# A change to a kernel

A Trainium2 kernel in raw Bass. Each change is traced through the code before it is run; then its result is given, and at the end why.

## The inputs

From the reference program:

~~~python
D_MODEL = 1024
BATCH = 1
SEQ = 256
DEPTH = 1
ATT_WIDTH = D_MODEL // 2
ATT_HEAD_DIM = 64
ATT_HEADS = ATT_WIDTH // ATT_HEAD_DIM
MOBA_BLOCK = 256
MOBA_TOPK = 3
MOBA_QCHUNK = 64
SSM_WIDTH = D_MODEL // 2
SSM_GROUP = 16
SSM_GROUPS = SSM_WIDTH // SSM_GROUP
SSM_STATE = 64
IN_WIDTH = 3 * ATT_WIDTH + SSM_WIDTH + 2 * D_MODEL
MEM_LEN = 256
XATTN_HEADS = 4
XATTN_HEAD_DIM = D_MODEL // 8
XATTN_WIDTH = XATTN_HEADS * XATTN_HEAD_DIM
N_EXPERTS = 32
EXPERT_TOPK = 4
D_FF = D_MODEL
SWIGLU_LIMIT = 7.0
SWIGLU_ALPHA = 1.702
MOE_BLOCK = 256
RMS_EPS = 1e-6
NEG_INF = -1e30
kernel_name = "hybrid_moba_s5_xattn_moe_layer"
~~~

The reference program's inputs, by name, type and shape:

~~~text
x: float32 [1, 256, 1024]
mem: float32 [1, 256, 1024]
g_mix: float32 [1, 1024]
w_in: float32 [1, 1024, 4096]
a_re: float32 [1, 32, 64]
a_im: float32 [1, 32, 64]
log_dt: float32 [1, 32]
b_re: float32 [1, 32, 64, 16]
b_im: float32 [1, 32, 64, 16]
c_re: float32 [1, 32, 16, 64]
c_im: float32 [1, 32, 16, 64]
d_skip: float32 [1, 32, 16]
w_glu: float32 [1, 512, 2048]
w_proj_a: float32 [1, 512, 1024]
w_out: float32 [1, 1024, 1024]
g_xattn: float32 [1, 1024]
g_mem: float32 [1, 1024]
w_xq: float32 [1, 1024, 512]
w_xkv: float32 [1, 1024, 1024]
w_xo: float32 [1, 512, 1024]
g_moe: float32 [1, 1024]
w_router: float32 [1, 1024, 32]
b_router: float32 [1, 32]
w_gu: float32 [1, 32, 1024, 2048]
b_gu: float32 [1, 32, 2048]
w_dn: float32 [1, 32, 1024, 1024]
b_dn: float32 [1, 32, 1024]
g_final: float32 [1024]
~~~

## The kernel

This version passes the check below. Parts that the changes do not touch are left out, as marked.

~~~python
from contextlib import ExitStack
import concourse.bass as bass
from concourse import mybir
F32 = mybir.dt.float32
I32 = mybir.dt.int32
U32 = mybir.dt.uint32
ALU = mybir.AluOpType
ACT = mybir.ActivationFunctionType
AX = mybir.AxisListType.X
P = 128
D = 1024
S = 256
TT = S // P
KD = D // P
HEADS, DH = 8, 64
XH, XDH = 4, 128
G, NS, GC = 32, 64, 16
PAIRS = G // 2
QG = 4
E, TOPK, FF = 32, 4, 1024
SLOTS = 64
ROUNDS = S // SLOTS
HALF = 512
EPS = 1e-6
NEG = -1e30
LIMIT, ALPHA = 7.0, 1.702
ROUND = 12582912.0
TWO_PI = 6.2831850
OFF = 16384.0
FW = 6
SLOT = 2048
STEPS = PAIRS + 2
MM = 4
R_ARE, R_LDT, R_DSK, R_AIM, R_GAIN = 0, 32, 48, 64, 80
N_ROWS = R_GAIN + 4 * KD
def dense_weights():
    order = [("w_in", "cols", 1536 + 256 * i) for i in range(2)]
    order += [("w_in", "cols", 256 * i) for i in range(6)]
    order += [("w_in", "cols", 2048 + 256 * i) for i in range(8)]
    order += [("w_proj_a", "wide", 512 * i) for i in range(2)]
    order += [("w_glu", "wide", c) for c in (0, 1024, 512, 1536)]
    order += [("w_out", "rows", 2 * i) for i in range(4)]
    order += [("w_xkv", "cols", 256 * i) for i in range(2)]
    order += [("w_xq", "cols", 256 * i) for i in range(2)]
    order += [("w_xkv", "cols", 512 + 256 * i) for i in range(2)]
    order += [("w_xo", "rows", 2 * i) for i in range(2)]
    return order
def last_units():
    out = [("u", 1), ("u", 3), ("q", 1), ("q", 3), ("k", 1), ("k", 3), ("v", 0, 1), ("v", 1, 1)]
    out += [("z", c) for c in range(1, PAIRS, 2)]
    out += [("ya", 3), ("ya", 7), ("zb", 3), ("zg", 3), ("zb", 7), ("zg", 7)]
    out += [None, None, None, ("out", 1, 1), ("xk", 1), ("xk", 3), ("xq", 1), ("xq", 3), ("xv", 0, 1), ("xv", 1, 1)]
    return out + [None, ("xo", 1, 1)]
def units():
    def tiles(name, t):
        return [((name, t, kq), "dve") for kq in range(2)]
# ... lines 57 to 86 left out
def build_layer(nc, x, mem, g_mix, w_in, a_re, a_im, log_dt, b_re, b_im, c_re, c_im, d_skip, w_glu, w_proj_a,
# ... lines 88 to 97 left out
    with ExitStack() as ctx:
        sem_names = {}
        def sem(name):
            sem_names[name] = ctx.enter_context(nc.semaphore(name))
            return sem_names[name]
# ... lines 103 to 105 left out
        arena = ctx.enter_context(nc.sbuf_tensor("arena", [P, total], F32))
        def at(start, n):
            return arena[:, start:start + n]
        def take(n):
            top[0] += n
            assert top[0] <= total, top[0]
            return top[0] - n
        ring0 = take(KD * 2 * FF + (FF // P) * D)
        gu_ring = [at(ring0 + k * 2 * FF, 2 * FF) for k in range(KD)]
        dn_ring = [at(ring0 + KD * 2 * FF + k * D, D) for k in range(FF // P)]
# ... lines 116 to 145 left out
        front0 = take(FW * SLOT)
        front = [at(front0 + s * SLOT, SLOT) for s in range(FW)]
        h_base = take(TT * D)
# ... lines 149 to 152 left out
        nT_base = take(KD * S)
# ... lines 154 to 159 left out
        merged_base = take(KD * S)
        mergedT = at(merged_base, KD * S).rearrange("p (k s) -> p k s", k=KD)
        junk = at(merged_base, TT * D).rearrange("p (t n) -> p t n", t=TT)
        n2T = at(merged_base, KD * S).rearrange("p (k s) -> p k s", k=KD)
        xp = at(merged_base, 2048).rearrange("p (b t s) -> p b t s", b=4, t=TT)
        gfin = at(merged_base, D)
        ct_base = take(3 * PAIRS * 32)
        Ct = at(ct_base, 3 * PAIRS * 32).rearrange("p (w j m) -> p w j m", w=3, j=PAIRS)
        router = at(ct_base, KD * E).rearrange("p (k e) -> p k e", k=KD)
        bdn = at(ct_base + 256, D)
        ident = at(take(P), P)
        ones = at(take(P), P)
        tri = at(take(P), P)
        mask = at(take(384), 384)
        sc = at(take(768), 768).rearrange("p (b n) -> p b n", b=2)
        scT = at(take(384), 384)
        yskip = at(take(S), S)
        gtmp = at(take(S), S)
        cols = at(take(N_ROWS), N_ROWS)
        rows_base = take(P)
        rows = at(rows_base, P)
        ldt = at(take(2), 2)
        par = at(take(14 * 16), 14 * 16).rearrange("p (n j) -> p n j", n=14)
        iota16 = at(take(16), 16)
        slot_no = at(take(2 * SLOTS), 2 * SLOTS)
        exp_no = at(rows_base, E)
        stat = at(take(64), 64)
# ... lines 187 to 189 left out
        gate_w = at(take(2 * 33), 2 * 33).rearrange("p (t e) -> p t e", t=TT)
        pos = at(take(2 * 33), 2 * 33).rearrange("p (t e) -> p t e", t=TT)
        top8 = at(take(16), 16).rearrange("p (t e) -> p t e", t=TT)
        topi = ctx.enter_context(nc.sbuf_tensor("topi", [P, TT, 8], U32))
        topf = at(take(16), 16).rearrange("p (t e) -> p t e", t=TT)
        brt = at(take(E), E)
        rounds_i = ctx.enter_context(nc.sbuf_tensor("rounds_i", [P, 1], I32))
        f0 = [front0]
        def moe(n):
            f0[0] += n
            assert f0[0] <= front0 + FW * SLOT
            return at(f0[0] - n, n)
        xeT = [moe(KD * SLOTS).rearrange("p (k s) -> p k s", k=KD) for _ in range(2)]
        pick = [moe(TT * SLOTS).rearrange("p (t s) -> p t s", t=TT) for _ in range(2)]
        spread = [moe(TT * 2 * SLOTS).rearrange("p (t s) -> p t s", t=TT) for _ in range(2)]
        spreadT = [moe(TT * P).rearrange("p (t s) -> p t s", t=TT) for _ in range(2)]
        gate_c, up_c, gate_t, gated, hid = [moe(HALF) for _ in range(5)]
        hidT = moe(HALF).rearrange("p (b s) -> p b s", b=4)
        y_sb = [moe(HALF) for _ in range(2)]
        bias_row = moe(2 * FF)
        GT = moe(S)
        psum = ctx.enter_context(nc.psum_tensor("psum", [P, 8, HALF], F32))
        BU, Y, DN = 4, 6, 7
        own_bank = {("logits", 0): BU, ("logits", 1): BU + 1, ("pos",): DN, ("GT",): BU}
        x_in = [sem(f"x_in{t}") for t in range(TT)]
        mem_in, rows_in, b_in, c_in = sem("mem_in"), sem("rows_in"), sem("b_in"), sem("c_in")
# ... lines 216 to 238 left out
        xmax_s, xprob_s = sem("xmax_s"), sem("xprob_s")
        rt1, rt2, chosen_s, rounds_s, GT_s = sem("rt1"), sem("rt2"), sem("chosen_s"), sem("rounds_s"), sem("GT_s")
        gu_in = [sem(f"gu_in{k}") for k in range(KD)]
        dn_in = [sem(f"dn_in{k}") for k in range(FF // P)]
        bias_in = sem("bias_in")
        bias_used, gu_used, dn_used = sem("bias_used"), sem("gu_used"), sem("dn_used")
        pick_s, gather_s, xe_s = sem("pick_s"), sem("gather_s"), sem("xe_s")
        gu_read, gate_cs, tanh_s, hid_s = sem("gu_read"), sem("gate_cs"), sem("tanh_s"), sem("hid_s")
        hidT_ps, hidT_s, spT_ps, spT_s, y_ready = sem("hidT_ps"), sem("hidT_s"), sem("spT_ps"), sem("spT_s"), sem("y_ready")
        acc_s, outd, outn = sem("acc_s"), sem("outd"), sem("outn")
        y_zero = sem("y_zero")
        block = ctx.enter_context(nc.Block())
        def bank_of(u):
            return own_bank.get(u, number[u] % MM)
        def arrived(eng, n):
            eng.wait_ge(w_in_s[n % FW], 16 * (n // FW + 1))
        def ready(eng, u):
            eng.wait_ge(mm, number[u] + 1)
        def evacuated(eng, u):
            eng.wait_ge(unit_read[reader[u]], rank[u] + 1)
        def later_rounds(eng, body):
            eng.wait_ge(rounds_s, 1)
            n = eng.value_load(rounds_i[0:1, 0:1], min_val=1, max_val=ROUNDS)
            with eng.Fori(1, ROUNDS) as r:
                with eng.If(n > r):
                    body(r)
            return n
        def expert_loads(sp, i, e, first):
            gu = w_gu[0].rearrange("e (k p) n -> (e k) p n", p=P)
            dn = w_dn[0].rearrange("e (k p) n -> (e k) p n", p=P)
            if not first:
                sp.wait_ge(bias_used, i)
                sp.dma_start(bias_row[0:1, :], b_gu[0, bass.ds(e, 1), :]).then_inc(bias_in, 16)
            for k in range(KD):
                if first:
                    sp.dma_start(gu_ring[k], gu[k]).then_inc(gu_in[k], 16)
                else:
                    sp.wait_ge(gu_used, (i - 1) * KD + k + 1)
                    sp.dma_start(gu_ring[k], gu[bass.ds(e * KD + k, 1)].rearrange("a p n -> p (a n)")).then_inc(gu_in[k], 16)
            for k in range(FF // P):
                if first:
                    sp.dma_start(dn_ring[k], dn[k]).then_inc(dn_in[k], 16)
                else:
                    sp.wait_ge(dn_used, (i - 1) * (FF // P) + k + 1)
                    sp.dma_start(dn_ring[k], dn[bass.ds(e * (FF // P) + k, 1)].rearrange("a p n -> p (a n)")).then_inc(dn_in[k], 16)
        @block.sync
        def _(sp):
            for t in range(TT):
                sp.dma_start(h[:, t, :], x[0, t * P:(t + 1) * P, :]).then_inc(x_in[t], 16)
            def load(n):
                name, cut, c = order[n]
                if n >= FW:
                    if last_user[n - FW] is None:
                        sp.wait_ge(rows_used, last_user[:n - FW + 1].count(None))
                    else:
                        ready(sp, last_user[n - FW])
                w, dst = weights[name], front[n % FW]
                if cut == "rows":
                    sp.dma_start(dst.rearrange("p (k n) -> p k n", k=2),
                                 w.rearrange("(k p) n -> p k n", p=P)[:, c:c + 2, :]).then_inc(w_in_s[n % FW], 16)
                else:
                    k = 8 if cut == "cols" else 4
                    sp.dma_start(dst.rearrange("p (k n) -> p k n", k=k),
                                 w.rearrange("(k p) n -> p k n", p=P)[:, :, c:c + SLOT // k]).then_inc(w_in_s[n % FW], 16)
            load(0)
            sp.wait_ge(cleared, 1)
# ... lines 305 to 327 left out
            for n in range(FW, len(order)):
                load(n)
            sp.wait_ge(merged_s, KD)
            expert_loads(sp, 0, 0, True)
            sp.dma_start(router, w_router[0].rearrange("(k p) e -> p k e", p=P)).then_inc(router_in, 16)
            sp.dma_start(bdn[0:E, :], b_dn[0]).then_inc(router_in, 16)
            sp.dma_start(brt[0:1, :], b_router).then_inc(router_in, 16)
            ready(sp, ("xo", TT - 1, 1))
            sp.dma_start(bias_row[0:1, :], b_gu[0, 0:1, :]).then_inc(bias_in, 16)
            sp.dma_start(gfin, g_final.partition_broadcast(P)).then_inc(gfin_in, 16)
            with sp.Fori(1, E) as e:
                expert_loads(sp, e, e, False)
            def again(r):
                with sp.Fori(0, E) as e:
                    expert_loads(sp, r * E + e, e, False)
            later_rounds(sp, again)
            for t in range(TT):
                for hf in range(2):
                    cs = slice(hf * HALF, (hf + 1) * HALF)
                    sp.wait_ge(outd, 2 * t + hf + 1)
                    sp.dma_start(out[0, t * P:(t + 1) * P, cs], h[:, t, cs]).then_inc(outn, 16)
            sp.wait_ge(outn, 16 * TT * 2)
        @block.gpsimd
        def _(pool):
            gp = nc.gpsimd
            gp.memset(rows, 0.0).then_inc(cleared, 1)
            gp.memset(stat, 0.0).then_inc(cleared, 1)
            gp.memset(at(p_base, 1024), 0.0).then_inc(cleared, 1)
            gp.memset(ident, 0.0)
            gp.memset(ones, 1.0)
            gp.memset(mask, 0.0)
            gp.memset(at(ct_base, 3 * PAIRS * 32), 0.0)
            gp.iota(iota16, [[1, 16]], base=0, channel_multiplier=0, allow_small_or_imprecise_dtypes=True)
            gp.iota(slot_no, [[0, 2], [1, SLOTS]], base=0, channel_multiplier=0, allow_small_or_imprecise_dtypes=True)
            pool.drain()
            gp.memset(stat[:, 32:34], -0.5)
            gp.affine_select(out=ident, in_=ident, compare_op=ALU.not_equal, fill=1.0, base=0,
                             pattern=[[-1, P]], channel_multiplier=1)
            gp.affine_select(out=tri, in_=ones, compare_op=ALU.is_gt, fill=0.0, base=0,
                             pattern=[[1, P]], channel_multiplier=-1)
            for c in (0, 256):
                gp.affine_select(out=mask[:, c:c + P], in_=mask[:, c:c + P], compare_op=ALU.is_ge, fill=NEG, base=0,
                                 pattern=[[-1, P]], channel_multiplier=1)
            pool.drain()
            gp.memset(stat[:, 34:35], 0.0).then_inc(consts, 1)
            def root(n):
                for t in range(TT):
                    pool.wait_ge(ms, 2 * n + t - 1)
                    gp.tensor_tensor(stat[:, 4 + t:5 + t], stat[:, 2 + t:3 + t], stat[:, 32:33], ALU.pow).then_inc(rstd_s, 1)
            root(1)
            root(2)
            for j in range(PAIRS):
                pool.wait_ge(state_s, j + 1)
                pool.wait_ge(turn_s, j // 4 + 1)
                if j >= 4:
                    pool.wait_ge(y_s, j // 4)
                else:
                    evacuated(pool, ("C", 1))
                for w in range(2):
                    last = gp.tensor_tensor(prod[:, j % 4, w], state[:, j % 2],
                                            turns[:, j, w, :].unsqueeze(1).broadcast_to((P, 2, S)), ALU.mult)
                last.then_inc(prod_s, 1)
            gp.iota(exp_no, [[1, E]], base=0, channel_multiplier=0, allow_small_or_imprecise_dtypes=True)
            root(3)
            root(4)
            pool.drain()
            gp.memset(stat[:, 35:36], 0.0).then_inc(consts, 1)
            root(5)
        @block.scalar
        def _(act):
            sa = nc.scalar
            def squares(t, src, scratch):
                sa.activation(scratch, src, ACT.Square, accum_out=stat[:, t:t + 1]).then_inc(sq, 1)
            act.wait_ge(cleared, 2)
            sa.activation(stat[:, 42:43], stat[:, 43:44], ACT.Square)
            for t in range(TT):
                act.wait_ge(x_in[t], 16)
                squares(t, h[:, t, :], junk[:, t, :])
            def evacuate(u, dst, scale=1.0, func=ACT.Copy, part=slice(0, P)):
                ready(act, u)
                sa.activation(dst, psum[part, bank_of(u), 0:dst.free_size()], func, scale=scale).then_inc(unit_read["act"], 1)
            act.wait_ge(par_s, 1)
            sa.activation(par[:, 3], cols[:, R_LDT:R_LDT + 16], ACT.Tanh, scale=1.0 / 16).then_inc(apar_s, 1)
            act.wait_ge(par_s, 2)
            sa.activation(par[:, 5], par[:, 4], ACT.Tanh, scale=0.5).then_inc(apar_s, 1)
            act.wait_ge(par_s, 3)
            for w in range(2):
                last = sa.activation(par[:, 8 + w], par[:, 6 + w], ACT.Sin, scale=TWO_PI)
            sa.activation(par[:, 10], par[:, 13], ACT.Sin, scale=TWO_PI / 2).then_inc(apar_s, 1)
            def turn(g):
                act.wait_ge(ang_s, g + 1)
                t = turns[:, 4 * g:4 * g + 4].rearrange("p j c s -> p (j c s)")
                sa.activation(t, t, ACT.Sin, scale=TWO_PI).then_inc(turn_s, 1)
            for c in range(4):
                evacuate(("u", c), uT[:, c, :])
# ... lines 423 to 435 left out
            def exps(hd):
                act.wait_ge(smax_s, hd + 1)
                b = sc[:, hd % 2]
                sa.activation(b[:, 0:P], b[:, 0:P], ACT.Exp, bias=stat[:, 12:13] if hd % 2 == 0 else stat[:, 14:15],
                              accum_out=stat[:, 16 + 2 * (hd % 2):17 + 2 * (hd % 2)])
                sa.activation(b[:, P:384], b[:, P:384], ACT.Exp, bias=stat[:, 13:14] if hd % 2 == 0 else stat[:, 15:16],
                              accum_out=stat[:, 17 + 2 * (hd % 2):18 + 2 * (hd % 2)]).then_inc(exp_s, 1)
            def gelu_act(q):
                act.wait_ge(gl1, q + 1)
                sa.activation(gtmp, yskip, ACT.Square).then_inc(gl2, 1)
                act.wait_ge(gl3, q + 1)
                sa.activation(gtmp, gtmp, ACT.Tanh, scale=0.7978845608028654).then_inc(gl2, 1)
            for j in range(STEPS):
                if j % 2 == 0 and j < PAIRS:
# ... lines 450 to 486 left out
            def xT(hd):
                evacuate(("XT", hd), xpT[:, hd].rearrange("p m s -> p (m s)"))
# ... lines 489 to 496 left out
            for t in range(TT):
                act.wait_ge(rt1, t + 1)
                last = sa.activation(gate_w[:, t, 0:E], logit[:, t, :], ACT.Exp, bias=stat[:, 36 + t:37 + t])
            last.then_inc(rt2, 1)
            act.wait_ge(y_zero, 1)
            sa.activation(stat[:, 40:41], stat[:, 34:35], ACT.Copy).then_inc(y_ready, 1)
            def expert(i, b):
                act.wait_ge(gate_cs, i + 1)
                sa.activation(gate_t, gate_c, ACT.Tanh, scale=ALPHA / 2).then_inc(tanh_s, 1)
                act.wait_ge(hidT_ps, i + 1)
                sa.activation(hidT.rearrange("p b s -> p (b s)"), psum[:, DN, :], ACT.Copy, scale=0.5).then_inc(hidT_s, 1)
                act.wait_ge(spT_ps, i + 1)
                sa.activation(spreadT[b].rearrange("p t s -> p (t s)"), psum[:, 6, 0:TT * P], ACT.Copy).then_inc(spT_s, 1)
                act.wait_ge(dn_used, (i + 1) * KD)
                sa.activation(y_sb[b], psum[:, DN, :], ACT.Copy).then_inc(y_ready, 1)
            def sweep(r):
                with act.Fori(0, E // 2) as e2:
                    for b in range(2):
                        expert(r * E + e2 * 2 + b, b)
# ... lines 516 to 521 left out
        def _(dve):
# ... lines 523 to 525 left out
            def mean_square(n, t):
                dve.wait_ge(sq, 2 * n + t - 1)
                ve.tensor_scalar(stat[:, 2 + t:3 + t], stat[:, t:t + 1], 1.0 / D, EPS, ALU.mult, ALU.add).then_inc(ms, 1)
            def normalise(n, t, src):
                dve.wait_ge(rstd_s, 2 * n + t - 1)
                ve.tensor_scalar(xn[:, t, :], src[:, t, :], stat[:, 4 + t:5 + t], None, ALU.mult).then_inc(xn_s, 1)
            def transposed(name, g, t, dst):
                for kq in range(2):
                    u = (name, t, kq)
                    ready(dve, u)
                    o = R_GAIN + g * KD + 4 * kq
                    ve.tensor_tensor(dst[:, 4 * kq:4 * kq + 4, t * P:(t + 1) * P],
                                     psum[:, bank_of(u), :].rearrange("p (k s) -> p k s", k=4),
                                     cols[:, o:o + 4].unsqueeze(2).broadcast_to((P, 4, P)), ALU.mult).then_inc(read, 1)
            dve.wait_ge(rows_in, 8 * 16)
            dve.wait_ge(consts, 1)
            ve.tensor_copy(rows[R_LDT:R_LDT + PAIRS, :].rearrange("j (two p) -> j two p", two=2),
                           ldt[R_LDT:R_LDT + PAIRS, :].unsqueeze(2).broadcast_to((PAIRS, 2, NS))).then_inc(ldt_rows, 1)
            for t in range(TT):
                mean_square(1, t)
# ... lines 546 to 555 left out
            def one_over_ratio(dst, t, tmp):
                ve.tensor_scalar(tmp, t, -1.0, 1.0, ALU.mult, ALU.add)
                fence()
                ve.reciprocal(tmp, tmp)
                fence()
                ve.scalar_tensor_tensor(dst, t, 1.0, tmp, ALU.add, ALU.mult)
                fence()
# ... lines 563 to 567 left out
            fence()
            ve.tensor_tensor(frac, cols[:, R_AIM:R_AIM + 16], dt, ALU.mult).then_inc(par_s, 1)
            fence()
            ve.tensor_scalar(frac, frac, 1.0 / 6.283185307179586, None, ALU.mult)
            fence()
            def reduce(dst, src, tmp, add=0.0):
                ve.tensor_scalar(dst, src, 1.0, add, ALU.mult, ALU.add)
                fence()
                ve.tensor_scalar(tmp, dst, ROUND, ROUND, ALU.add, ALU.subtract)
                fence()
                ve.tensor_tensor(dst, dst, tmp, ALU.subtract)
                fence()
# ... lines 580 to 658 left out
            for g in range(4):
# ... lines 660 to 667 left out
                fence()
                ve.tensor_tensor(four, four, whole, ALU.subtract).then_inc(ang_s, 1)
            for t in range(TT):
                mean_square(2, t)
            for t in range(TT):
                normalise(2, t, xn)
            def scan(j):
# ... lines 675 to 678 left out
                ve.tensor_tensor(m_cos, bu, turns[:, j, 0, :].unsqueeze(1).broadcast_to((P, 2, S)), ALU.mult)
                ve.tensor_tensor(m_sin, bu, turns[:, j, 1, :].unsqueeze(1).broadcast_to((P, 2, S)), ALU.mult).then_inc(bu_read, 1)
                fence()
                ve.tensor_tensor(drive[:, 0], m_cos[:, 0], m_sin[:, 1], ALU.add)
# ... lines 683 to 690 left out
            def softmax_head(hd):
# ... lines 692 to 694 left out
                if hd >= 2:
                    dve.wait_ge(mm, number[("T", hd - 2)] + 1)
                ve.scalar_tensor_tensor(b, psum[:, bank_of(u), 0:384], DH ** -0.5, mask, ALU.mult, ALU.add).then_inc(read, 1)
                fence()
                o = 12 + 2 * (hd % 2)
# ... lines 700 to 703 left out
            def normalise_head(hd):
                dve.wait_ge(exp_s, hd + 1)
                b = sc[:, hd % 2]
                o = 16 + 2 * (hd % 2)
                ve.reciprocal(stat[:, 10:12], stat[:, o:o + 2])
                fence()
                ve.tensor_scalar(b[:, 0:P], b[:, 0:P], stat[:, 10:11], None, ALU.mult)
                ve.tensor_scalar(b[:, P:384], b[:, P:384], stat[:, 11:12], None, ALU.mult).then_inc(prob_s, 1)
            def gelu_dve(q):
                dve.wait_ge(y_s, q + 1)
                if q:
                    fence()
                ve.scalar_tensor_tensor(yskip, uT[:, q, :], cols[:, R_DSK + q:R_DSK + q + 1], psum[:, Y, 0:S],
                                        ALU.mult, ALU.add).then_inc(gl1, 1)
                dve.wait_ge(gl2, 2 * q + 1)
                ve.tensor_scalar(gtmp, gtmp, 0.044715, 1.0, ALU.mult, ALU.add)
                fence()
                ve.tensor_tensor(gtmp, gtmp, yskip, ALU.mult).then_inc(gl3, 1)
                dve.wait_ge(gl2, 2 * q + 2)
                ve.scalar_tensor_tensor(geluT[:, q, :], gtmp, 1.0, yskip, ALU.add, ALU.mult).then_inc(gelu_s, 1)
# ... lines 724 to 755 left out
            def residual_norm(name, n, first_tile):
                for t in range(TT):
                    for hf in range(2):
                        u = (name, t, hf)
                        ready(dve, u)
                        cs = slice(hf * HALF, (hf + 1) * HALF)
                        ve.tensor_tensor(h[:, t, cs], h[:, t, cs], psum[:, bank_of(u), :], ALU.add).then_inc(read, 1)
                    if t:
                        transposed(*first_tile)
                    mean_square(n, t)
                    normalise(n, t, h)
# ... lines 767 to 778 left out
                for t in range(TT):
                    last = ve.tensor_scalar(xp[:, hd, t, :], xp[:, hd, t, :], xstat[:, 24 + 2 * hd + t:25 + 2 * hd + t], None, ALU.mult)
                last.then_inc(xprob_s, 1)
            residual_norm("xo", 4, ("n3T", 3, 0, nT))
            ve.memset(y_sb[0], 0.0).then_inc(gu_read, 1)
            ve.memset(y_sb[1], 0.0)
            transposed("n3T", 3, 1, nT)
            ve.memset(spreadT[0], 0.0)
            ve.memset(spreadT[1], 0.0).then_inc(y_zero, 1)
            dve.wait_ge(consts, 2)
            for t in range(TT):
                u = ("logits", t)
                ready(dve, u)
                ve.tensor_copy(logit[:, t, :], psum[:, bank_of(u), 0:E]).then_inc(read, 1)
# ... lines 793 to 816 left out
            fence()
            ve.tensor_copy(gate_w[:, :, E:E + 1], gate_w[:, :, 0:1]).then_inc(rt1, 1)
            u = ("pos",)
            ready(dve, u)
# ... lines 821 to 833 left out
            ready(dve, u)
            ve.tensor_copy(GT[0:E, :], psum[0:E, bank_of(u), 0:S]).then_inc(GT_s, 1)
            fence()
            gain_e = cols[:, R_GAIN + 3 * KD:R_GAIN + 4 * KD].unsqueeze(2).broadcast_to((P, KD, SLOTS))
            def one_hots(col, b):
                for t in range(TT):
                    ve.tensor_scalar(pick[b][:, t, :], slot_no[:, 0:SLOTS], pos[:, t, col], None, ALU.is_equal)
                for t in range(TT):
                    last = ve.tensor_scalar(spread[b][:, t, :], slot_no, pos[:, t, col], gate_w[:, t, col],
                                            ALU.is_equal, ALU.mult)
                last.then_inc(pick_s, 1)
            def gathered(i, b):
                dve.wait_ge(gather_s, i + 1)
                ve.tensor_tensor(xeT[b], psum[:, 6, :].rearrange("p (k s) -> p k s", k=KD), gain_e, ALU.mult).then_inc(xe_s, 1)
            one_hots(slice(0, 1), 0)
            gathered(0, 0)
            def expert(i, e, b):
                dve.wait_ge(gu_used, i * KD + 1)
                one_hots(bass.ds(e + 1, 1), 1 - b)
                gathered(i + 1, 1 - b)
                dve.wait_ge(gu_used, (i + 1) * KD)
                ve.tensor_scalar(gate_c, psum[:, 4, :], LIMIT, None, ALU.min).then_inc(gate_cs, 1)
                ve.tensor_scalar(up_c, psum[:, 5, :], LIMIT, -LIMIT, ALU.min, ALU.max).then_inc(gu_read, 1)
                fence()
                ve.scalar_tensor_tensor(gated, up_c, 1.0, gate_c, ALU.add, ALU.mult)
                fence()
                dve.wait_ge(tanh_s, i + 1)
                ve.scalar_tensor_tensor(hid, gate_t, 1.0, gated, ALU.add, ALU.mult).then_inc(hid_s, 1)
            def sweep(r):
                with dve.Fori(0, E // 2) as e2:
                    for b in range(2):
                        expert(r * E + e2 * 2 + b, e2 * 2 + b, b)
            def later(r):
                fence()
                ve.tensor_scalar(pos, pos, float(SLOTS), None, ALU.subtract)
                fence()
                sweep(r)
# ... lines 871 to 882 left out
        def _(pe):
            te = nc.tensor
            done_blocks = [0]
            def open_unit(u):
                if number[u] >= MM:
                    evacuated(pe, plan[number[u] - MM][0])
                return psum[:, bank_of(u), :]
            def transposes(name, n_norm, t):
                for kq in range(2):
                    ps = open_unit((name, t, kq))
                    pe.wait_ge(xn_s, 2 * n_norm + t - 1)
                    for k in range(4):
                        last = te.transpose(ps[:, k * P:(k + 1) * P], xn[:, t, (4 * kq + k) * P:(4 * kq + k + 1) * P], ident)
                    last.then_inc(mm, 1)
            def next_block():
                n = done_blocks[0]
                done_blocks[0] += 1
                arrived(pe, n)
                return front[n % FW]
            def column_unit(u, w, c, rhs, kn):
                ps = open_unit(u)
                for k in range(kn):
                    last = te.matmul(ps[:, 0:S], w[:, k, c * P:(c + 1) * P], rhs[:, k, :], start=(k == 0), stop=(k == kn - 1))
                last.then_inc(mm, 1)
            pe.wait_ge(consts, 1)
            ps = open_unit(("rows",))
            pe.wait_ge(ldt_rows, 1)
            te.transpose(ps[:, 0:N_ROWS], rows[0:N_ROWS, :], ident[0:N_ROWS, 0:N_ROWS]).then_inc(mm, 1)
            for t in range(TT):
                transposes("nT", 1, t)
# ... lines 913 to 942 left out
            def drive_in(j):
                if j >= 2:
                    pe.wait_ge(bu_read, j - 1)
                if j % 4 == 0:
                    evacuated(pe, ("u", j // 4))
                o = 32 * (j % 4)
                for w in range(2):
                    last = te.matmul(psum[:, BU + j % 2, w * S:(w + 1) * S], Bd[o:o + 32, w, j // 4, :],
                                     uT[o:o + 32, j // 4, :], start=True, stop=True)
                last.then_inc(bu_s, 1)
            def y_out(q):
                pe.wait_ge(prod_s, 4 * (q + 1))
                if q == 0:
                    evacuated(pe, ("C", 1))
                else:
                    pe.wait_ge(gl1, q)
                for n, (w, m, c) in enumerate(((0, 0, 0), (2, 0, 1), (1, 1, 1), (2, 1, 0))):
                    for jj in range(4):
                        last = te.matmul(psum[32 * jj:32 * jj + 32, Y, 0:S], Ct[:, w, 4 * q + jj, :], prod[:, jj, m, c, :],
                                         start=(n == 0), stop=(n == 3))
                last.then_inc(y_s, 1)
            def scores(hd):
                ps = open_unit(("S", hd))
                o, c = DH * (hd % 2), hd // 2
                if hd % 2 == 0:
                    evacuated(pe, ("k", c))
                te.matmul(ps[:, 0:P], qT[o:o + DH, c, 0:P], kT[o:o + DH, c, 0:P], start=True, stop=True)
                te.matmul(ps[:, P:384], qT[o:o + DH, c, P:S], kT[o:o + DH, c, :], start=True, stop=True).then_inc(mm, 1)
            def probs_T(hd):
                ps = open_unit(("T", hd))
                pe.wait_ge(prob_s, hd + 1)
                b = sc[:, hd % 2]
                for n in range(3):
                    last = te.transpose(ps[:, n * P:(n + 1) * P], b[:, n * P:(n + 1) * P], ident)
                last.then_inc(mm, 1)
            def weighted(hd):
                open_unit(("O", hd))
                evacuated(pe, ("T", hd))
                evacuated(pe, ("v", 1, 1))
                o = DH * (hd % 2)
                ps = psum[o:o + DH, bank_of(("O", hd)), :]
                te.matmul(ps[:, 0:S], v_sb[:, 0, hd * DH:(hd + 1) * DH], scT[:, 0:S], start=True, stop=False)
                te.matmul(ps[:, P:S], v_sb[:, 1, hd * DH:(hd + 1) * DH], scT[:, S:384], start=False, stop=True).then_inc(mm, 1)
            for j in range(STEPS):
                if j < PAIRS:
# ... lines 988 to 1059 left out
            def xprobs_T(hd):
                ps = open_unit(("XT", hd))
                pe.wait_ge(xprob_s, hd + 1)
                for m in range(TT):
                    for t in range(TT):
                        last = te.transpose(ps[:, m * S + t * P:m * S + (t + 1) * P], xp[:, hd, t, m * P:(m + 1) * P], ident)
                last.then_inc(mm, 1)
# ... lines 1067 to 1076 left out
            for t in range(TT):
# ... lines 1078 to 1081 left out
                for k in range(KD):
                    te.matmul(ps[:, 0:E], nT[:, k, t * P:(t + 1) * P], router[:, k, :], start=(k == 0), stop=False)
                te.matmul(ps[:, 0:E], ones[0:1, 0:P], brt[0:1, :], start=False, stop=True).then_inc(mm, 1)
            for t in range(TT):
                for hf in range(2):
                    te.matmul(psum[:, 2 * t + hf, :], ident, h[:, t, hf * HALF:(hf + 1) * HALF], start=True, stop=False)
            ps = open_unit(("pos",))
            pe.wait_ge(chosen_s, TT)
            te.matmul(ps[:, 0:E], tri, chosen[:, 0, :], start=True, stop=True)
            te.matmul(ps[:, E:2 * E], ones, chosen[:, 0, :], start=True, stop=False)
            te.matmul(ps[:, E:2 * E], tri, chosen[:, 1, :], start=False, stop=True)
            te.matmul(ps[:, 2 * E:3 * E], ones, chosen[:, 0, :], start=True, stop=False)
            te.matmul(ps[:, 2 * E:3 * E], ones, chosen[:, 1, :], start=False, stop=True).then_inc(mm, 1)
            ps = open_unit(("GT",))
            pe.wait_ge(rt1, TT + 1)
# ... lines 1097 to 1099 left out
            def gather(i, b):
                pe.wait_ge(pick_s, i + 1)
                for k in range(KD):
                    for t in range(TT):
                        last = te.matmul(psum[:, 6, k * SLOTS:(k + 1) * SLOTS], xn[:, t, k * P:(k + 1) * P], pick[b][:, t, :],
                                         start=(t == 0), stop=(t == TT - 1))
                last.then_inc(gather_s, 1)
            gather(0, 0)
            pe.wait_ge(GT_s, 1)
            for t in range(TT):
                for hf in range(2):
                    cs = slice(hf * HALF, (hf + 1) * HALF)
                    te.matmul(psum[:, 2 * t + hf, :], GT[0:E, t * P:(t + 1) * P], bdn[0:E, cs], start=False, stop=False,
                              skip_group_check=True)
            def combine(b, tile, stop=False):
                for hf in range(2):
                    last = te.matmul(psum[:, 2 * tile + hf, :], spreadT[b][hf * SLOTS:(hf + 1) * SLOTS, tile, :],
                                     y_sb[b][hf * SLOTS:(hf + 1) * SLOTS, :], start=False, stop=stop, skip_group_check=not stop)
                return last
            def expert(i, b):
                pe.wait_ge(gu_read, i + 1)
                pe.wait_ge(xe_s, i + 1)
                pe.wait_ge(bias_in, 16 * (i + 1))
                for gu in range(2):
                    for hf in range(2):
                        last = te.matmul(psum[hf * SLOTS:(hf + 1) * SLOTS, 4 + gu, :], ones[0:1, 0:SLOTS],
                                         bias_row[0:1, gu * FF + hf * HALF:gu * FF + (hf + 1) * HALF], start=True, stop=False)
                last.then_inc(bias_used, 1)
                for k in range(KD):
                    pe.wait_ge(gu_in[k], 16 * (i + 1))
                    for gu in range(2):
                        for hf in range(2):
                            last = te.matmul(psum[hf * SLOTS:(hf + 1) * SLOTS, 4 + gu, :], xeT[b][:, k, :],
                                             gu_ring[k][:, gu * FF + hf * HALF:gu * FF + (hf + 1) * HALF],
                                             start=False, stop=(k == KD - 1))
                    last.then_inc(gu_used, 1)
                    if k == 4:
                        pe.wait_ge(y_ready, i + 1)
                        gather(i + 1, 1 - b)
                for t in range(TT):
                    combine(1 - b, t)
                pe.wait_ge(xe_s, i + 2)
                for t in range(TT):
                    last = te.transpose(psum[:, 6, t * P:(t + 1) * P], spread[b][:, t, :], ident)
                last.then_inc(spT_ps, 1)
                pe.wait_ge(hid_s, i + 1)
                for n in range(4):
                    last = te.transpose(psum[:, DN, n * P:(n + 1) * P], hid[:, n * P:(n + 1) * P], ident)
                last.then_inc(hidT_ps, 1)
                pe.wait_ge(hidT_s, i + 1)
                for k in range(FF // P):
                    pe.wait_ge(dn_in[k], 16 * (i + 1))
                    n, c = k % 4, k // 4
                    for hf in range(2):
                        last = te.matmul(psum[hf * SLOTS:(hf + 1) * SLOTS, DN, :], hidT[:, n, c * SLOTS:(c + 1) * SLOTS],
                                         dn_ring[k][:, hf * HALF:(hf + 1) * HALF], start=(k == 0), stop=(k == FF // P - 1))
                    last.then_inc(dn_used, 1)
            def sweep(r):
                with pe.Fori(0, E // 2) as e2:
                    for b in range(2):
                        expert(r * E + e2 * 2 + b, b)
            sweep(0)
            n = later_rounds(pe, sweep)
            pe.wait_ge(y_ready, n * E + 1)
            for t in range(TT):
                combine(1, t, True).then_inc(acc_s, 1)
_INS = ["x", "mem", "g_mix", "w_in", "a_re", "a_im", "log_dt", "b_re", "b_im", "c_re", "c_im", "d_skip", "w_glu",
        "w_proj_a", "w_out", "g_xattn", "g_mem", "w_xq", "w_xkv", "w_xo", "g_moe", "w_router", "b_router", "w_gu",
        "b_gu", "w_dn", "b_dn", "g_final"]
def kernel(**inputs):
# ... lines 1170 to 1175 left out
    for name in _INS:
        a = _np.ascontiguousarray(inputs[name])
        arrays[f"in_{name}"] = a
        args.append(nc.dram_tensor(f"in_{name}", a.shape, _mybir.dt.from_np(a.dtype), kind="ExternalInput").ap())
    out = nc.dram_tensor("out_dram", (1, S, D), F32, kind="ExternalOutput").ap()
# ... lines 1181 to 1184 left out
~~~

## The check

Each version is built for the chip and then run in the instruction-level simulator with its race detector on. The run must end, and the outputs must be finite and agree with the reference within bounds. A version can fail by a data race, a semaphore race, a deadlock, NaN or inf, wrong values, a read of memory that it has not written, or a refusal by the build. The simulator fills memory that was never written with NaN and refuses most reads of bytes that still belong to an earlier tile.

## Change 1, to the kernel above

~~~diff
--- before.py
+++ after.py
@@ -2,6 +2,7 @@
 import concourse.bass as bass
 from concourse import mybir
 F32 = mybir.dt.float32
+BF16 = mybir.dt.bfloat16
 I32 = mybir.dt.int32
 U32 = mybir.dt.uint32
 ALU = mybir.AluOpType
@@ -162,7 +163,7 @@
         junk = at(merged_base, TT * D).rearrange("p (t n) -> p t n", t=TT)
         n2T = at(merged_base, KD * S).rearrange("p (k s) -> p k s", k=KD)
         xp = at(merged_base, 2048).rearrange("p (b t s) -> p b t s", b=4, t=TT)
-        gfin = at(merged_base, D)
+        gfin = at(merged_base + D, D)
         ct_base = take(3 * PAIRS * 32)
         Ct = at(ct_base, 3 * PAIRS * 32).rearrange("p (w j m) -> p w j m", w=3, j=PAIRS)
         router = at(ct_base, KD * E).rearrange("p (k e) -> p k e", k=KD)
@@ -170,11 +171,13 @@
         ident = at(take(P), P)
         ones = at(take(P), P)
         tri = at(take(P), P)
-        mask = at(take(384), 384)
+        mask_base = take(384)
+        mask = at(mask_base, 384)
         sc = at(take(768), 768).rearrange("p (b n) -> p b n", b=2)
         scT = at(take(384), 384)
         yskip = at(take(S), S)
         gtmp = at(take(S), S)
+        bgu_raw = at(mask_base, 2 * FF)
         cols = at(take(N_ROWS), N_ROWS)
         rows_base = take(P)
         rows = at(rows_base, P)
@@ -206,8 +209,13 @@
         gate_c, up_c, gate_t, gated, hid = [moe(HALF) for _ in range(5)]
         hidT = moe(HALF).rearrange("p (b s) -> p b s", b=4)
         y_sb = [moe(HALF) for _ in range(2)]
-        bias_row = moe(2 * FF)
         GT = moe(S)
+        pick_bias = [moe(SLOTS // 2).bitcast(BF16) for _ in range(2)]
+        expert_rows = moe(E + 1)
+        bgu = at(front0 + 4 * SLOT + SLOT // 2, FF).bitcast(BF16)
+        early = [at(front0 + 5 * SLOT, SLOT), bgu_raw, at(front0 + 3 * SLOT + SLOT // 2, SLOT), at(nT_base + KD * S, SLOT),
+                 at(nT_base + KD * S + SLOT, SLOT), at(nT_base, SLOT), at(h_base, SLOT)]
+        assert f0[0] <= front0 + 3 * SLOT + SLOT // 2
         psum = ctx.enter_context(nc.psum_tensor("psum", [P, 8, HALF], F32))
         BU, Y, DN = 4, 6, 7
         own_bank = {("logits", 0): BU, ("logits", 1): BU + 1, ("pos",): DN, ("GT",): BU}
@@ -240,13 +248,13 @@
         rt1, rt2, chosen_s, rounds_s, GT_s = sem("rt1"), sem("rt2"), sem("chosen_s"), sem("rounds_s"), sem("GT_s")
         gu_in = [sem(f"gu_in{k}") for k in range(KD)]
         dn_in = [sem(f"dn_in{k}") for k in range(FF // P)]
-        bias_in = sem("bias_in")
-        bias_used, gu_used, dn_used = sem("bias_used"), sem("gu_used"), sem("dn_used")
+        bgu_in, bgu_s = sem("bgu_in"), sem("bgu_s")
+        opened = sem("opened")
+        gu_used, dn_used = sem("gu_used"), sem("dn_used")
         pick_s, gather_s, xe_s = sem("pick_s"), sem("gather_s"), sem("xe_s")
         gu_read, gate_cs, tanh_s, hid_s = sem("gu_read"), sem("gate_cs"), sem("tanh_s"), sem("hid_s")
         hidT_ps, hidT_s, spT_ps, spT_s, y_ready = sem("hidT_ps"), sem("hidT_s"), sem("spT_ps"), sem("spT_s"), sem("y_ready")
         acc_s, outd, outn = sem("acc_s"), sem("outd"), sem("outn")
-        y_zero = sem("y_zero")
         block = ctx.enter_context(nc.Block())
         def bank_of(u):
             return own_bank.get(u, number[u] % MM)
@@ -263,24 +271,15 @@
                 with eng.If(n > r):
                     body(r)
             return n
-        def expert_loads(sp, i, e, first):
+        def expert_loads(sp, i, e, early=()):
             gu = w_gu[0].rearrange("e (k p) n -> (e k) p n", p=P)
             dn = w_dn[0].rearrange("e (k p) n -> (e k) p n", p=P)
-            if not first:
-                sp.wait_ge(bias_used, i)
-                sp.dma_start(bias_row[0:1, :], b_gu[0, bass.ds(e, 1), :]).then_inc(bias_in, 16)
-            for k in range(KD):
-                if first:
-                    sp.dma_start(gu_ring[k], gu[k]).then_inc(gu_in[k], 16)
-                else:
-                    sp.wait_ge(gu_used, (i - 1) * KD + k + 1)
-                    sp.dma_start(gu_ring[k], gu[bass.ds(e * KD + k, 1)].rearrange("a p n -> p (a n)")).then_inc(gu_in[k], 16)
+            for k in range(len(early), KD):
+                sp.wait_ge(gu_used, (i - 1) * KD + k + 1)
+                sp.dma_start(gu_ring[k], gu[bass.ds(e * KD + k, 1)].rearrange("a p n -> p (a n)")).then_inc(gu_in[k], 16)
             for k in range(FF // P):
-                if first:
-                    sp.dma_start(dn_ring[k], dn[k]).then_inc(dn_in[k], 16)
-                else:
-                    sp.wait_ge(dn_used, (i - 1) * (FF // P) + k + 1)
-                    sp.dma_start(dn_ring[k], dn[bass.ds(e * (FF // P) + k, 1)].rearrange("a p n -> p (a n)")).then_inc(dn_in[k], 16)
+                sp.wait_ge(dn_used, (i - 1) * (FF // P) + k + 1)
+                sp.dma_start(dn_ring[k], dn[bass.ds(e * (FF // P) + k, 1)].rearrange("a p n -> p (a n)")).then_inc(dn_in[k], 16)
         @block.sync
         def _(sp):
             for t in range(TT):
@@ -328,18 +327,34 @@
             for n in range(FW, len(order)):
                 load(n)
             sp.wait_ge(merged_s, KD)
-            expert_loads(sp, 0, 0, True)
+            for part in range(3):
+                sp.dma_start(bgu_raw[part * E:(part + 1) * E, :], b_gu[0]).then_inc(bgu_in, 16)
+            for k in range(KD):
+                sp.dma_start(gu_ring[k], w_gu[0, 0, k * P:(k + 1) * P, :]).then_inc(gu_in[k], 16)
+            for k in range(FF // P):
+                sp.dma_start(dn_ring[k], w_dn[0, 0, k * P:(k + 1) * P, :]).then_inc(dn_in[k], 16)
             sp.dma_start(router, w_router[0].rearrange("(k p) e -> p k e", p=P)).then_inc(router_in, 16)
             sp.dma_start(bdn[0:E, :], b_dn[0]).then_inc(router_in, 16)
             sp.dma_start(brt[0:1, :], b_router).then_inc(router_in, 16)
-            ready(sp, ("xo", TT - 1, 1))
-            sp.dma_start(bias_row[0:1, :], b_gu[0, 0:1, :]).then_inc(bias_in, 16)
+            for k, place in enumerate(early):
+                if k == 0:
+                    ready(sp, ("xq", 3))
+                elif k == 1:
+                    sp.wait_ge(bgu_s, 1)
+                elif k == 2:
+                    ready(sp, ("xo", TT - 1, 1))
+                elif k == 5:
+                    ready(sp, ("logits", TT - 1))
+                elif k == 6:
+                    sp.wait_ge(opened, 1)
+                sp.dma_start(place, w_gu[0, 1, k * P:(k + 1) * P, :]).then_inc(gu_in[k], 16)
             sp.dma_start(gfin, g_final.partition_broadcast(P)).then_inc(gfin_in, 16)
-            with sp.Fori(1, E) as e:
-                expert_loads(sp, e, e, False)
+            expert_loads(sp, 1, 1, early)
+            with sp.Fori(2, E) as e:
+                expert_loads(sp, e, e)
             def again(r):
                 with sp.Fori(0, E) as e:
-                    expert_loads(sp, r * E + e, e, False)
+                    expert_loads(sp, r * E + e, e)
             later_rounds(sp, again)
             for t in range(TT):
                 for hf in range(2):
@@ -498,8 +513,6 @@
                 act.wait_ge(rt1, t + 1)
                 last = sa.activation(gate_w[:, t, 0:E], logit[:, t, :], ACT.Exp, bias=stat[:, 36 + t:37 + t])
             last.then_inc(rt2, 1)
-            act.wait_ge(y_zero, 1)
-            sa.activation(stat[:, 40:41], stat[:, 34:35], ACT.Copy).then_inc(y_ready, 1)
             def expert(i, b):
                 act.wait_ge(gate_cs, i + 1)
                 sa.activation(gate_t, gate_c, ACT.Tanh, scale=ALPHA / 2).then_inc(tanh_s, 1)
@@ -779,12 +792,22 @@
                 for t in range(TT):
                     last = ve.tensor_scalar(xp[:, hd, t, :], xp[:, hd, t, :], xstat[:, 24 + 2 * hd + t:25 + 2 * hd + t], None, ALU.mult)
                 last.then_inc(xprob_s, 1)
+            dve.wait_ge(bgu_in, 48)
+            ve.tensor_copy(bgu[0:3 * E, :], bgu_raw[0:3 * E, :])
+            for part in (1, 2):
+                fence()
+                for lo in range(part * E, 3 * E, E):
+                    ve.tensor_tensor(bgu_raw[lo:lo + E, :], bgu_raw[lo:lo + E, :], bgu[lo:lo + E, :], ALU.subtract)
+                fence()
+                for lo in range(part * E, 3 * E, E):
+                    last = ve.tensor_copy(bgu[lo:lo + E, :], bgu_raw[lo:lo + E, :])
+            last.then_inc(bgu_s, 1)
             residual_norm("xo", 4, ("n3T", 3, 0, nT))
-            ve.memset(y_sb[0], 0.0).then_inc(gu_read, 1)
-            ve.memset(y_sb[1], 0.0)
             transposed("n3T", 3, 1, nT)
-            ve.memset(spreadT[0], 0.0)
-            ve.memset(spreadT[1], 0.0).then_inc(y_zero, 1)
+            for part in range(3):
+                rs = slice(part * E, (part + 1) * E)
+                ve.tensor_copy(expert_rows[rs, 0:E], ident[rs, rs])
+                ve.tensor_copy(expert_rows[rs, E:E + 1], ident[rs, part * E:part * E + 1])
             dve.wait_ge(consts, 2)
             for t in range(TT):
                 u = ("logits", t)
@@ -839,9 +862,9 @@
                 for t in range(TT):
                     ve.tensor_scalar(pick[b][:, t, :], slot_no[:, 0:SLOTS], pos[:, t, col], None, ALU.is_equal)
                 for t in range(TT):
-                    last = ve.tensor_scalar(spread[b][:, t, :], slot_no, pos[:, t, col], gate_w[:, t, col],
+                    ve.tensor_scalar(spread[b][:, t, :], slot_no, pos[:, t, col], gate_w[:, t, col],
                                             ALU.is_equal, ALU.mult)
-                last.then_inc(pick_s, 1)
+                ve.tensor_copy(pick_bias[b][0:3 * E, :], expert_rows[0:3 * E, col].broadcast_to((3 * E, SLOTS))).then_inc(pick_s, 1)
             def gathered(i, b):
                 dve.wait_ge(gather_s, i + 1)
                 ve.tensor_tensor(xeT[b], psum[:, 6, :].rearrange("p (k s) -> p k s", k=KD), gain_e, ALU.mult).then_inc(xe_s, 1)
@@ -1084,7 +1107,8 @@
                 te.matmul(ps[:, 0:E], ones[0:1, 0:P], brt[0:1, :], start=False, stop=True).then_inc(mm, 1)
             for t in range(TT):
                 for hf in range(2):
-                    te.matmul(psum[:, 2 * t + hf, :], ident, h[:, t, hf * HALF:(hf + 1) * HALF], start=True, stop=False)
+                    last = te.matmul(psum[:, 2 * t + hf, :], ident, h[:, t, hf * HALF:(hf + 1) * HALF], start=True, stop=False)
+            last.then_inc(opened, 1)
             ps = open_unit(("pos",))
             pe.wait_ge(chosen_s, TT)
             te.matmul(ps[:, 0:E], tri, chosen[:, 0, :], start=True, stop=True)
@@ -1105,39 +1129,41 @@
                                          start=(t == 0), stop=(t == TT - 1))
                 last.then_inc(gather_s, 1)
             gather(0, 0)
-            pe.wait_ge(GT_s, 1)
-            for t in range(TT):
-                for hf in range(2):
-                    cs = slice(hf * HALF, (hf + 1) * HALF)
-                    te.matmul(psum[:, 2 * t + hf, :], GT[0:E, t * P:(t + 1) * P], bdn[0:E, cs], start=False, stop=False,
-                              skip_group_check=True)
             def combine(b, tile, stop=False):
                 for hf in range(2):
                     last = te.matmul(psum[:, 2 * tile + hf, :], spreadT[b][hf * SLOTS:(hf + 1) * SLOTS, tile, :],
                                      y_sb[b][hf * SLOTS:(hf + 1) * SLOTS, :], start=False, stop=stop, skip_group_check=not stop)
                 return last
-            def expert(i, b):
-                pe.wait_ge(gu_read, i + 1)
-                pe.wait_ge(xe_s, i + 1)
-                pe.wait_ge(bias_in, 16 * (i + 1))
+            def expert(i, b, first=False, early=()):
+                if first:
+                    pe.wait_ge(GT_s, 1)
+                else:
+                    pe.wait_ge(gu_read, i)
                 for gu in range(2):
                     for hf in range(2):
-                        last = te.matmul(psum[hf * SLOTS:(hf + 1) * SLOTS, 4 + gu, :], ones[0:1, 0:SLOTS],
-                                         bias_row[0:1, gu * FF + hf * HALF:gu * FF + (hf + 1) * HALF], start=True, stop=False)
-                last.then_inc(bias_used, 1)
+                        te.matmul(psum[hf * SLOTS:(hf + 1) * SLOTS, 4 + gu, :], pick_bias[b][0:3 * E, :],
+                                  bgu[0:3 * E, gu * FF + hf * HALF:gu * FF + (hf + 1) * HALF], start=True, stop=False)
+                pe.wait_ge(xe_s, i + 1)
                 for k in range(KD):
+                    w = early[k] if k < len(early) else gu_ring[k]
                     pe.wait_ge(gu_in[k], 16 * (i + 1))
                     for gu in range(2):
                         for hf in range(2):
                             last = te.matmul(psum[hf * SLOTS:(hf + 1) * SLOTS, 4 + gu, :], xeT[b][:, k, :],
-                                             gu_ring[k][:, gu * FF + hf * HALF:gu * FF + (hf + 1) * HALF],
+                                             w[:, gu * FF + hf * HALF:gu * FF + (hf + 1) * HALF],
                                              start=False, stop=(k == KD - 1))
                     last.then_inc(gu_used, 1)
                     if k == 4:
-                        pe.wait_ge(y_ready, i + 1)
+                        if not first:
+                            pe.wait_ge(y_ready, i)
                         gather(i + 1, 1 - b)
                 for t in range(TT):
-                    combine(1 - b, t)
+                    if first:
+                        for hf in range(2):
+                            te.matmul(psum[:, 2 * t + hf, :], GT[0:E, t * P:(t + 1) * P], bdn[0:E, hf * HALF:(hf + 1) * HALF],
+                                      start=False, stop=False, skip_group_check=True)
+                    else:
+                        combine(1 - b, t)
                 pe.wait_ge(xe_s, i + 2)
                 for t in range(TT):
                     last = te.transpose(psum[:, 6, t * P:(t + 1) * P], spread[b][:, t, :], ident)
@@ -1154,13 +1180,17 @@
                         last = te.matmul(psum[hf * SLOTS:(hf + 1) * SLOTS, DN, :], hidT[:, n, c * SLOTS:(c + 1) * SLOTS],
                                          dn_ring[k][:, hf * HALF:(hf + 1) * HALF], start=(k == 0), stop=(k == FF // P - 1))
                     last.then_inc(dn_used, 1)
+            expert(0, 0, first=True)
+            expert(1, 1, early=early)
+            with pe.Fori(1, E // 2) as e2:
+                for b in range(2):
+                    expert(e2 * 2 + b, b)
             def sweep(r):
                 with pe.Fori(0, E // 2) as e2:
                     for b in range(2):
                         expert(r * E + e2 * 2 + b, b)
-            sweep(0)
             n = later_rounds(pe, sweep)
-            pe.wait_ge(y_ready, n * E + 1)
+            pe.wait_ge(y_ready, n * E)
             for t in range(TT):
                 combine(1, t, True).then_inc(acc_s, 1)
 _INS = ["x", "mem", "g_mix", "w_in", "a_re", "a_im", "log_dt", "b_re", "b_im", "c_re", "c_im", "d_skip", "w_glu",
~~~

### Trace

1. The diff, hunk by hunk.
 - BF16 is added; `gfin` moves to `merged_base + D`.
 - `bgu_raw` is laid over mask, sc, scT, yskip and gtmp.
 - `bias_row` goes. `pick_bias`, `expert_rows`, `bgu` and seven `early` places come.
 - `bias_in`, `bias_used` and `y_zero` go. `bgu_in`, `bgu_s` and `opened` come.
 - `expert_loads` loses `first` and skips `len(early)` gate/up tiles.
 - SP loads the biases three times, expert 0, then seven tiles of expert 1 early, each incrementing `gu_in[k]`.
 - ACT loses the initial `y_ready` increment. DVE loses its memsets and the initial `gu_read` increment.
 - DVE splits the bias into three bf16 parts and fills `expert_rows`; `one_hots` adds `pick_bias`.
 - PE increments `opened`, opens banks 4 and 5 with a bf16 matmul, moves the `GT` matmuls into expert 0, and peels experts 0 and 1.

2. Space. The `moe` sums are xeT 1024, pick 256, spread 512, spreadT 512, five halves 2560, hidT 512, y_sb 1024, GT 256, pick_bias 64, expert_rows 33: 6753 words. The assert allows 3*2048+1024 = 7168. `early[2]` is 7168..9216, `bgu` 9216..10240, `early[0]` 10240..12288, which ends the front area. `bgu_raw` needs 2048, and 384+768+384+256+256 = 2048. These are disjoint.

3. Are the front slots free when reused? `order` has 34 entries, so slot 5 last holds n=29, whose last user is ("xq", 3); `early[0]` waits `ready(sp, ("xq", 3))`. Slot 4 last holds n=28, last user ("xq", 1); `bgu` is written after the cross-attention probabilities of every head, which need all queries. Slot 3 last holds n=33, last user ("xo", 1, 1), the wait for `early[2]`. `expert_rows` follows `transposed("n3T", 3, 1, nT)`, which needs PE work after xo. All closed by those waits.

4. Is `bgu_raw` free at its DMA? `load(33)` comes before it and waits for the last user of n=27, ("xk", 3), long after the self-attention and GELU units; `merged_s >= KD` follows. Other uses in omitted lines cannot be checked. DVE waits for 48, the full total of three DMAs. Pass 1 subtracts on partitions 32 and 64, pass 2 on 64 only, giving high, middle and low parts with fences between. Both inputs of each subtraction start on the same partition. `bgu_s` comes on the last copy, so `early[1]` cannot overwrite earlier.

5. The bias matmul. `pick_bias[b][0:96, :]` is [96, 64] bf16 and `bgu` [96, 512] bf16; the output is one fp32 bank half, 64 partitions at 0 or 64. Both operands start at partition 0. Column e of `expert_rows` has a one in rows e, 32+e and 64+e, so the three parts sum. `one_hots(bass.ds(e + 1, 1), ...)` reaches column 32 at e=31, and column 32 copies expert 0, right for a later round. `start=True` is issued separately on the two pairs of quadrants, so neither clears the other's bits; the fp32 matmuls then accumulate.

6. Is `pick_bias` ordered? `gather(i, b)` waits `pick_s >= i + 1`, now on the copy after the spread ops, and precedes expert i's bias matmul on PE. Before rewriting the other buffer, DVE waits `gu_used >= i * KD + 1`, so expert i-1's bias matmul is past; the Trainium skill's TensorE page has matmuls completing in program order.

7. Counts after the removed increments. Expert i waits `gu_read >= i`: 1 for i=1, 31 for i=31, each after DVE's last read of banks 4 and 5 for i-1. Expert 0 waits `GT_s >= 1`; the GT copy follows both logits reads on DVE, so banks 4 and 5 are free. For i>=1, `y_ready >= i` follows ACT's copy out of bank 6 for i-1. Expert 0 skips it, but `xe_s >= 1` says `gathered(0, 0)` has read bank 6. The end waits `n * E`, matching n*32 increments. Expert 0 has no earlier y, so `GT` replaces `combine`, and the zero fills are no longer needed.

8. `opened` and `h`. It is on the last of four identity matmuls, and the readers of `h` for norm 4 precede the logits through xn and nT. `early[6]` therefore follows them. `early[5]` waits for the last logits matmul, which follows the last printed read of nT. `early[3]` and `early[4]` cover lines left out after `nT_base`; whether a scratch for squares lies there cannot be told from the printed lines.

9. Do SP's waits make a cycle? `bgu_s` needs `bgu_in`, issued earlier; `opened` needs the router, issued earlier. `expert_loads(sp, 1, 1, early)` covers k=7, waiting `gu_used >= 8`, given by expert 0. No cycle appears.

10. Do the increments of `gu_in[k]` stay separable? Expert 0 issues `sp.dma_start(gu_ring[k], w_gu[0, 0, ...]).then_inc(gu_in[k], 16)`. The early loop then issues `sp.dma_start(place, w_gu[0, 1, ...]).then_inc(gu_in[k], 16)`. PE has `pe.wait_ge(gu_in[k], 16 * (i + 1))`: 16 for expert 0, 32 for expert 1. Does anything between the two DMAs establish that the first has landed?
 - k=0: SP waits `ready(sp, ("xq", 3))`, a count of matmuls that use neither `gu_ring[0]` nor `gu_in[0]`.
 - k=1: `bgu_s`, set by DVE after the bias DMAs, not the expert DMA.
 - k=2, 3, 4: the xo units. k=5: logits, which depend on the router DMAs. k=6: `opened`.
 No printed wait on `gu_in[k]` or `gu_used` stands between. In the old code the second load waited `gu_used >= (i - 1) * KD + k + 1`, i.e. k+1 for expert 1, which PE gives only after passing its wait for expert 0. That line now runs for expert 1 only at k=7.

11. Could issue order on SP's queue order the two? The Trainium skill's DMA page says completion is not FIFO per issuing engine, and that two DMAs in flight on one semaphore can let a wait for the first pass on increments of the second. So, unless a wait that PE has already passed shows that expert 0's load has landed, `gu_in[0] >= 16` may be met by a mix, for instance 10 from expert 0 and 6 from `early[0]`, while `gu_ring[0]` is incomplete. The same condition holds for k=1 to 6. k=7 is clean.

12. Weighing. The banks, bias arithmetic, adjusted counts and printed buffer reuse close. The question of steps 10 and 11 does not: no printed wait on `gu_in[k]` or `gu_used` stands between the two DMAs. A lack of ordering, if it is there, is in the program on every schedule; stale data is only the possible consequence, as is an unordered read of `gu_ring[k]` behind it. The forecast is a semaphore race on `gu_in[k]`, with a pass remaining possible if the detector treats those same-queue DMAs as ordered.

Verdict before the run: it fails with a semaphore race (chance of passing: 17 in 100).

### Result

The version passed the check.

## Why change 1 passed

A near version deadlocked:

~~~text
DeadlockException: Deadlock detected!
simulate(): machine quiescent with 18 timeline(s) still parked — deadlock:
  The program has branches, so an instruction said to be still to come may never run.
  Core 0: PE is stuck at I-3114 (Matmult, kernel.py:1144): dve_read (Sem119) is 56 and must be >= 57. Everything found on this core that adds to it has run; DVE I-1719 (TensorReduce, kernel.py:
~~~

From that version to this one:

~~~diff
--- before.py
+++ after.py
@@ -1137,5 +1137,5 @@
             def expert(i, b, first=False, early=()):
                 if first:
-                    evacuated(pe, ("GT",))
+                    pe.wait_ge(GT_s, 1)
                 else:
                     pe.wait_ge(gu_read, i)
~~~

The place that could most easily have broken is the opening of bank 4 by expert 0. `("GT",): BU` puts the GT unit in bank 4, and the first bias matmul overwrites that bank with `start=True`. In the old code `pe.wait_ge(GT_s, 1)` stood ahead of expert 0, before the `GT` matmuls; the old `wait_ge(gu_read, i + 1)` did not cover the copy, since for expert 0 an earlier memset met it. With those matmuls moved, a wait before expert 0's first bias matmul must cover DVE's copy of GT. `pe.wait_ge(GT_s, 1)` does: the copy out of that bank carries `.then_inc(GT_s, 1)`. It comes after both logits reads on DVE, and GT itself is then ready for the matmuls that use it.

The near version wrote `evacuated(pe, ("GT",))`, which waits on `unit_read[reader[u]]` for `rank[u] + 1`. The GT copy never adds to that counter. The message fits: `dve_read` is 56, must be at least 57, and everything found on the core that adds to it has run. Counted from the hunk header, line 1144 is the bias matmul, and only expert 0 takes this wait. The deciding rule comes from the code and this message: a wait must name a semaphore whose increments reach its count, as here `GT_s`, which the GT copy increments, and not `dve_read`.

Later counts hold: `gu_read >= i`, `y_ready >= i`, and `n * E` at the end. The pass by itself proves nothing about `gu_in[k]` on a chip; this version is not run there.

The trace in hindsight. Steps 10 to 12 went wrong as a forecast. They found that expert 0's and expert 1's loads add to one `gu_in[k]` for k = 0 to 6 with no printed wait on `gu_in[k]` or `gu_used` between them, which is correct. They then assumed that the checker reports this; it did not. No printed line shows how the detector treats two DMAs issued by SP, and step 12 named that doubt but gave a pass only 17 in 100. The Trainium skill's DMA page says that two DMAs in flight on one semaphore can let the first wait pass early; a simulator pass does not contradict that. This version still has that arrangement.

Step 7 reached the right line but gave half its reason: it cited the logits reads of banks 4 and 5, not that GT itself sits in bank 4 through `("GT",): BU`. It also did not compare `GT_s` with the counter that `evacuated` waits on, although `.then_inc(GT_s, 1)` is printed.

To carry over. When a change moves the first write to a PSUM bank behind a new wait, check that the bank's last reader, or a later compute instruction of its engine, increments the very semaphore waited on. For two DMAs in flight on one semaphore, look also for a wait that the reader has already passed and that shows the first has landed.
